# Two-layer trunk with three-branch mixing, convolutional feed-forward and RMS norms

A Trainium2 kernel in Tile, and a series of changes to it. Each change is traced through the code, then its result is given.

The kernel keeps the eight [128, 512] blocks of the residual in `X` and runs two layers, each a `mixing` (spatial gate, window pooling, decay-masked attention) followed by an `ffn` in two halves. Weights stream through `Weights`, which loads up to three slots ahead into five-slot pools, and each fp32 operand of a large matmul is split into a rounded `hi` and a remainder `lo` so that three matmuls, or two on stacked halves in `scores`, recover most of the precision. Norms accumulate squares as `X` is updated, and `rsqrt` refines a table square root by one Newton step. Most intermediate tiles share the tag `u` of the pool `units`, and all matmul outputs share eight PSUM banks. Semaphore waits are derived from the accesses to each tile, and slots are reused once every reader of the old tile has finished.

## The inputs

The reference program's inputs, by name, type and shape:

~~~text
x: float32 [1, 512, 1024]
norm1_g: float32 [2, 1024]
w_in: float32 [2, 1024, 2816]
a_vnorm_g: float32 [2, 256]
a_ws: float32 [2, 4, 128, 128]
a_bs: float32 [2, 4, 128]
b_w: float32 [2, 4, 64, 64]
b_scale: float32 [2, 256]
c_norm_g: float32 [2, 512]
w_out: float32 [2, 1024, 1024]
norm2_g: float32 [2, 1024]
w_up: float32 [2, 1024, 5632]
conv_w: float32 [2, 3, 5632]
conv_b: float32 [2, 5632]
w_down: float32 [2, 2816, 1024]
final_g: float32 [1024]
~~~

## The kernel

This version passes the check below.

~~~python
from contextlib import ExitStack
import numpy as np
import concourse.bass as bass
import concourse.tile as tile
from concourse import mybir
from concourse._compat import with_exitstack
from concourse.masks import make_identity
F32 = mybir.dt.float32
F32R = mybir.dt.float32r
AF = mybir.ActivationFunctionType
ALU = mybir.AluOpType
AX = mybir.AxisListType
P = 128
D = 1024
T = 512
DEPTH = 2
KT = D // P
NT = T // P
AW = 256
CW = 512
HEADS = 8
DH = 64
CHUNK = 64
DFF = 2816
FT = DFF // P
NHALF = 2
FH = FT // NHALF
WINS = (2, 4, 8, 16)
EPS = 1e-6
C_N1, C_N2, C_VG, C_BS, C_CG, C_CW, C_CB = 0, 8, 16, 18, 20, 24, 24 + 3 * 2 * FT
LC = C_CB + 2 * FT
C_FG = DEPTH * LC
NV = C_FG + KT
SLOTS_PER_LAYER = 96
LOOK = 3
class Weights:
    def __init__(self, tc, ctx, wflat):
        self.nc = tc.nc
        self.w = wflat
        self.raw_pool = ctx.enter_context(tc.tile_pool(name="wraw", bufs=5))
        self.hi_pool = ctx.enter_context(tc.tile_pool(name="whi", bufs=LOOK + 2))
        self.lo_pool = ctx.enter_context(tc.tile_pool(name="wlo", bufs=LOOK + 2))
        self.n = DEPTH * SLOTS_PER_LAYER
        self.next = 0
        self.slots = {}
    def first(self, load_x):
        nc = self.nc
        for s in range(4):
            raw = self.raw_pool.tile([P, 2, T], F32, tag="raw", name=f"wr{s}")
            hi = self.hi_pool.tile([P, 2, T], F32R, tag="hi", name=f"wh{s}")
            lo = self.lo_pool.tile([P, 2, T], F32R, tag="lo", name=f"wl{s}")
            for i in range(2):
                r = raw[:, i]
                nc.sync.dma_start(out=r, in_=self.w[s, :, i * T : (i + 1) * T])
                load_x(2 * s + i)
                nc.scalar.copy(hi[:, i], r)
                nc.vector.tensor_tensor(out=lo[:, i], in0=r, in1=hi[:, i].bitcast(F32), op=ALU.subtract)
            self.slots[s] = tuple(t.rearrange("p a (b c) -> p (a b) c", c=P) for t in (hi, lo))
        self.next = 4
    def _emit(self, s):
        nc = self.nc
        src = self.raw_pool.tile([P, KT, P], F32, tag="raw", name=f"wr{s}")
        nc.sync.dma_start(out=src, in_=self.w[s].rearrange("p (k c) -> p k c", k=KT))
        hi = self.hi_pool.tile([P, KT, P], F32R, tag="hi", name=f"wh{s}")
        lo = self.lo_pool.tile([P, KT, P], F32R, tag="lo", name=f"wl{s}")
        nc.scalar.copy(hi, src)
        nc.vector.tensor_tensor(out=lo, in0=src, in1=hi.bitcast(F32), op=ALU.subtract)
        self.slots[s] = (hi, lo)
        self.slots.pop(s - LOOK - 2, None)
    def get(self, s):
        while self.next < min(self.n, s + LOOK + 1):
            self._emit(self.next)
            self.next += 1
        return self.slots[s]
@with_exitstack
def trunk(ctx: ExitStack, tc: tile.TileContext, xT, wflat, vec, ws_t, bias_t, bw, rope, dmask, cnt, sel, out):
    nc = tc.nc
    cp = ctx.enter_context(tc.tile_pool(name="const", bufs=1))
    lp = ctx.enter_context(tc.tile_pool(name="layer", bufs=1))
    up = ctx.enter_context(tc.tile_pool(name="units", bufs=45))
    pp = ctx.enter_context(tc.tile_pool(name="padded", bufs=4))
    sp = ctx.enter_context(tc.tile_pool(name="small", bufs=4))
    qsp = ctx.enter_context(tc.tile_pool(name="qs", bufs=4))
    psp = ctx.enter_context(tc.tile_pool(name="ps", bufs=8, space=bass.MemoryType.PSUM))
    W = Weights(tc, ctx, wflat)
    def U(name, dt=F32, cols=T):
        return up.tile([P, cols], dt, tag="u", name=name)
    def PS(name):
        return psp.tile([P, T], F32, tag="ps", name=name)
    def f(ap):
        return ap.bitcast(F32)
    def split(src, name, cols=T):
        hi = U(name + "h", F32R, cols)
        lo = U(name + "l", F32R, cols)
        nc.scalar.copy(hi, src)
        nc.vector.tensor_tensor(out=lo, in0=src, in1=f(hi), op=ALU.subtract)
        return hi, lo
    X = []
    vecs = cp.tile([P, NV], F32, name="vecs")
    ident = cp.tile([P, P], F32, name="ident")
    make_identity(nc, ident)
    ones = cp.tile([P, 1], F32, name="ones")
    nc.vector.memset(ones, 1.0)
    eps = cp.tile([P, 1], F32, name="eps")
    nc.vector.memset(eps, EPS)
    selt = cp.tile([P, 2], F32, name="selt")
    nc.gpsimd.dma_start(out=selt, in_=sel)
    cntt = cp.tile([P, 2, 17], F32, name="cntt")
    nc.gpsimd.dma_start(out=cntt, in_=cnt)
    dmp = ctx.enter_context(tc.tile_pool(name="dm", bufs=3))
    def rsqrt(src, n, scale, name):
        m = sp.tile([P, n], F32, tag="rm", name=name + "m")
        nc.vector.tensor_scalar(out=m, in0=src, scalar1=-0.5 * scale, scalar2=-0.5 * EPS, op0=ALU.mult, op1=ALU.add)
        r0 = sp.tile([P, n], F32, tag="r0", name=name + "a")
        nc.scalar.activation(out=r0, in_=src, func=AF.Sqrt, scale=scale, bias=eps)
        nc.vector.reciprocal(r0, r0)
        nc.vector.tensor_tensor(out=m, in0=m, in1=r0, op=ALU.mult)
        nc.vector.tensor_tensor(out=m, in0=m, in1=r0, op=ALU.mult)
        r = sp.tile([P, n], F32, tag="rr", name=name + "r")
        nc.vector.scalar_tensor_tensor(out=r, in0=m, scalar=1.5, in1=r0, op0=ALU.add, op1=ALU.mult)
        return r
    class Norm:
        def __init__(self, name, col):
            self.name, self.col = name, col
            self.h, self.l = [], []
            self.s = None
        def feed(self, k, parts=True):
            n = f"{self.name}_{k}"
            if parts:
                g = vecs[:, self.col + k : self.col + k + 1]
                hi = U(n + "h", F32R)
                lo = U(n + "l", F32R)
                nc.scalar.activation(out=hi, in_=X[k], func=AF.Identity, scale=g)
                nc.vector.scalar_tensor_tensor(out=lo, in0=X[k], scalar=g, in1=f(hi), op0=ALU.mult, op1=ALU.subtract)
                self.h.append(hi)
                self.l.append(lo)
            sq = U(n + "q")
            nc.scalar.activation(out=sq, in_=X[k], func=AF.Square)
            if k == 0:
                self.s = sq
            elif k == KT - 1:
                self.last = sq
            else:
                nc.vector.tensor_tensor(out=self.s, in0=self.s, in1=sq, op=ALU.add)
        def stats(self):
            n = self.name
            ss = PS(n + "ss")
            for b in range(NT):
                bs = slice(b * P, (b + 1) * P)
                nc.tensor.matmul(ss[:, b : b + 1], self.s[:, bs], ones, start=True, stop=False)
                nc.tensor.matmul(ss[:, b : b + 1], self.last[:, bs], ones, start=False, stop=True)
            self.tok = rsqrt(ss[:, :NT], NT, 1.0 / D, n)
        def spread(self, copy=True):
            n = self.name
            rb = PS(n + "rb")
            for b in range(NT):
                nc.tensor.matmul(
                    rb[:, b * P : (b + 1) * P],
                    self.tok[:, b : b + 1].to_broadcast([P, P]),
                    ident,
                    start=True,
                    stop=True,
                )
            self.bc = rb
            if copy:
                self.bc = U(n + "bc")
                nc.scalar.copy(self.bc, rb)
    def mm3(ps, wt, k, xh, xl, first, last):
        hi, lo = wt
        nc.tensor.matmul(ps, hi[:, k, :], xh, start=first, stop=False)
        nc.tensor.matmul(ps, hi[:, k, :], xl, start=False, stop=False)
        nc.tensor.matmul(ps, lo[:, k, :], xh, start=False, stop=last)
    def proj(name, s, hs, ls, order=range(KT)):
        wt = W.get(s)
        ps = PS(name)
        order = list(order)
        for i, k in enumerate(order):
            mm3(ps, wt, k, hs[k], ls[k], i == 0, i == KT - 1)
        return ps
    def token_proj(name, s0, nslots, ncols, hs, ls):
        per = D // ncols
        pack = T // ncols
        full = [PS(f"{name}{b}") for b in range(NT // pack)]
        banks = [full[b // pack][:, (b % pack) * ncols : (b % pack + 1) * ncols] for b in range(NT)]
        for i in range(nslots):
            hi, lo = W.get(s0 + i)
            hi = hi.rearrange("p k c -> p (k c)").rearrange("p (k c) -> p k c", c=ncols)
            lo = lo.rearrange("p k c -> p (k c)").rearrange("p (k c) -> p k c", c=ncols)
            for kk in range(per):
                k = i * per + kk
                for b in range(NT):
                    o = banks[b]
                    bs = slice(b * P, (b + 1) * P)
                    nc.tensor.matmul(o, hs[k][:, bs], hi[:, kk, :], start=k == 0 and b % pack == 0, stop=False)
                    nc.tensor.matmul(o, hs[k][:, bs], lo[:, kk, :], start=False, stop=False)
                    nc.tensor.matmul(o, ls[k][:, bs], hi[:, kk, :], start=False, stop=k == KT - 1 and b % pack == pack - 1)
        return banks
    def mixing(l, nm, nxt):
        base = l * SLOTS_PER_LAYER
        vc = l * LC
        hs, ls = nm.h, nm.l
        def col(c):
            return vecs[:, vc + c : vc + c + 1]
        wst = lp.tile([P, 4, P], F32, tag="wst", name=f"wst{l}")
        nc.gpsimd.dma_start(out=wst, in_=ws_t[l])
        nc.gpsimd.memset(wst[CHUNK:P, :, 0:CHUNK], 0.0)
        bit = lp.tile([P, 2, P], F32, tag="bit", name=f"bit{l}")
        nc.gpsimd.dma_start(out=bit, in_=bias_t[l])
        bwt = lp.tile([P, 2, P], F32, tag="bwt", name=f"bwt{l}")
        nc.gpsimd.dma_start(out=bwt, in_=bw[l])
        cosr, sinr = U(f"cos{l}"), U(f"sin{l}")
        nc.gpsimd.dma_start(out=cosr, in_=rope[0])
        nc.gpsimd.dma_start(out=sinr, in_=rope[1])
        vb = token_proj(f"v{l}_", base, 4, CW, hs, ls)
        nm.stats()
        V = []
        def v_begin():
            for b in range(NT):
                vf = U(f"vf{l}_{b}")
                nc.scalar.activation(out=vf, in_=vb[b], func=AF.Identity, scale=nm.tok[:, b : b + 1])
                V.append(vf)
        def v_center(bs):
            mus = []
            for b in bs:
                mu = sp.tile([P, HEADS], F32, tag="mu", name=f"mu{l}_{b}")
                mus.append(mu)
                nc.vector.reduce_sum(mu, V[b].rearrange("p (h e) -> p h e", h=HEADS), axis=AX.X)
            for b, mu in zip(bs, mus):
                nc.vector.tensor_scalar(out=mu, in0=mu, scalar1=1.0 / DH, scalar2=None, op0=ALU.mult)
            for b, mu in zip(bs, mus):
                v3 = V[b].rearrange("p (h e) -> p h e", h=HEADS)
                nc.vector.tensor_tensor(
                    out=v3, in0=v3, in1=mu.unsqueeze(2).to_broadcast([P, HEADS, DH]), op=ALU.subtract
                )
            for b in bs:
                V[b] = split(V[b], f"V{l}_{b}")
        def rotated(name, ps):
            t, w = U(name + "t"), U(name + "w")
            nc.vector.tensor_tensor(out=t, in0=ps, in1=cosr, op=ALU.mult)
            for i in range(4):
                j = i ^ 1
                nc.scalar.copy(w[32 * i : 32 * i + 32], ps[32 * j : 32 * j + 32])
            nc.vector.tensor_tensor(out=w, in0=w, in1=sinr, op=ALU.mult)
            nc.vector.tensor_tensor(out=t, in0=t, in1=w, op=ALU.add)
            return t
        halves = (slice(0, DH), slice(DH, P))
        QS = {}
        def q(p):
            ps = proj(f"q{l}_{p}", base + 4 + 3 * p, hs, ls)
            if p == 0:
                nm.spread()
                nc.vector.tensor_tensor(out=cosr, in0=cosr, in1=nm.bc, op=ALU.mult)
                nc.vector.tensor_tensor(out=sinr, in0=sinr, in1=nm.bc, op=ALU.mult)
                v_begin()
            t = rotated(f"rq{l}_{p}", ps)
            qs = [qsp.tile([P, 2, T], F32R, tag="qs", name=f"qs{l}_{p}_{o}") for o in range(2)]
            for o in range(2):
                a, b = halves[o], halves[1 - o]
                nc.scalar.copy(qs[o][a, 0], t[a])
                nc.vector.tensor_tensor(out=qs[o][a, 1], in0=t[a], in1=f(qs[o])[a, 0], op=ALU.subtract)
                nc.gpsimd.dma_start(out=f(qs[o])[b], in_=f(qs[o])[a])
            QS[p] = qs
        def k(p):
            qs = QS.pop(p)
            t = rotated(f"rk{l}_{p}", proj(f"k{l}_{p}", base + 5 + 3 * p, hs, ls))
            for o in range(2):
                a, b = halves[o], halves[1 - o]
                ks = U(f"ks{l}_{p}_{o}", F32R)
                nc.scalar.copy(ks[a], t[a])
                nc.vector.tensor_tensor(out=ks[b], in0=t[a], in1=f(ks)[a], op=ALU.subtract)
                stacks[2 * p + o] = qs[o], ks
        stacks = {}
        S = {}
        y_sb = {}
        yn = {}
        def scores(h):
            qs, ks = stacks.pop(h)
            dmt = dmp.tile([P, P + T], F32, tag="dm", name=f"dm{l}_{h}")
            nc.sync.dma_start(out=dmt, in_=dmask[h])
            res = []
            for i, blocks in enumerate((((0, 0, 512, 0),), ((1, 128, 384, 0),), ((3, 256, 256, 0), (2, 256, 256, 256)))):
                ps = PS(f"sc{l}_{h}_{i}")
                n = 0
                for j, t0, w, o in blocks:
                    js = slice(j * P, (j + 1) * P)
                    nc.tensor.matmul(ps[:, o : o + w], ks[:, js], qs[:, 0, t0 : t0 + w], start=True, stop=False)
                    nc.tensor.matmul(ps[:, o : o + w], ks[:, js], qs[:, 1, t0 : t0 + w], start=False, stop=True)
                    n = o + w
                sf = U(f"sf{l}_{h}_{i}", F32, n)
                if i < 2:
                    nc.vector.tensor_tensor(out=sf, in0=ps[:, :n], in1=dmt[:, P : P + n], op=ALU.mult)
                else:
                    nc.vector.tensor_tensor(
                        out=sf.rearrange("p (a t) -> p a t", a=2),
                        in0=ps.rearrange("p (a t) -> p a t", a=2),
                        in1=bass.AP(tensor=dmt.tensor, offset=dmt.offset, ap=[dmt.ap[0], [P, 2], [1, 256]]),
                        op=ALU.mult,
                    )
                res.append(split(sf, f"S{l}_{h}_{i}", n))
            S[h] = res
        def ymix(h):
            s = S.pop(h)
            ps = PS(f"y{l}_{h}")
            todo = ((0, 0, 0, 512, 0), (1, 1, 128, 384, 0), (2, 2, 256, 256, 256), (3, 2, 256, 256, 0))
            cs = slice(h * DH, (h + 1) * DH)
            for j, i, t0, w, o in todo:
                sh, sl = s[i]
                vh, vl = V[j]
                dst = ps[:DH, t0 : t0 + w]
                nc.tensor.matmul(dst, vh[:, cs], sh[:, o : o + w], start=j == 0, stop=False)
                nc.tensor.matmul(dst, vh[:, cs], sl[:, o : o + w], start=False, stop=False)
                nc.tensor.matmul(dst, vl[:, cs], sh[:, o : o + w], start=False, stop=j == 3)
            p, odd = divmod(h, 2)
            if not odd:
                y_sb[p] = U(f"ysb{l}_{p}")
            nc.scalar.copy(y_sb[p][odd * DH : odd * DH + DH], ps[:DH])
            if odd:
                ysq[p] = U(f"ysq{l}_{p}")
                nc.scalar.activation(out=ysq[p], in_=y_sb[p], func=AF.Square)
        ysq = {}
        yr = {}
        def yvar(p):
            sq = ysq.pop(p)
            vps = PS(f"yv{l}_{p}")
            for b in range(NT):
                nc.tensor.matmul(vps[:, 2 * b : 2 * b + 2], sq[:, b * P : (b + 1) * P], selt, start=True, stop=True)
            yr[p] = rsqrt(vps[:, : 2 * NT], 2 * NT, 1.0 / DH, f"yr{l}_{p}")
        def ycat(p):
            r = yr.pop(p)
            rb = PS(f"yb{l}_{p}")
            for b in range(NT):
                for o in range(2):
                    nc.tensor.matmul(
                        rb[o * DH : o * DH + DH, b * P : (b + 1) * P],
                        r[:, 2 * b + o : 2 * b + o + 1].to_broadcast([P, DH]),
                        ident,
                        start=True,
                        stop=True,
                    )
            y = y_sb.pop(p)
            nc.vector.scalar_tensor_tensor(out=y, in0=y, scalar=col(C_CG + p), in1=rb, op0=ALU.mult, op1=ALU.mult)
            g = yn.pop(p)
            nc.vector.tensor_tensor(out=g, in0=g, in1=y, op=ALU.mult)
            cat[4 + p] = split(g, f"c{l}_{4 + p}")
        cat = [None] * KT
        def gate(p):
            ps = proj(f"g{l}_{p}", base + 6 + 3 * p, hs, ls)
            g = U(f"gs{l}_{p}")
            nc.vector.tensor_tensor(out=g, in0=ps, in1=nm.bc, op=ALU.mult)
            nc.scalar.activation(out=g, in_=g, func=AF.Silu)
            yn[p] = g
        def pool(i):
            ps = proj(f"xb{l}_{i}", base + 18 + i, hs, ls)
            PAD = 16
            def padded(n):
                t = pp.tile([P, PAD + T], F32, tag="pad", name=f"{n}{l}_{i}")
                nc.gpsimd.memset(t[:, :PAD], 0.0)
                return t
            xb = padded("xbp")
            nc.vector.tensor_tensor(out=xb[:, PAD:], in0=ps, in1=nm.bc, op=ALU.mult)
            pooled = U(f"pl{l}_{i}")
            cur, win = xb, 1
            while win < WINS[2 * i + 1]:
                nxt_s = padded(f"s{win}_")
                a, b = cur[:, PAD:], cur[:, PAD - win : PAD + T - win]
                if 2 * win < WINS[2 * i + 1]:
                    nc.vector.tensor_tensor(out=nxt_s[:, PAD:], in0=a, in1=b, op=ALU.add)
                else:
                    nc.vector.scalar_tensor_tensor(
                        out=nxt_s[:, PAD:], in0=b, scalar=selt[:, 1:2], in1=a, op0=ALU.mult, op1=ALU.add
                    )
                cur, win = nxt_s, 2 * win
            nc.vector.scalar_tensor_tensor(
                out=pooled, in0=cur[:, PAD:], scalar=cntt[:, i, 16:17], in1=xb[:, PAD:], op0=ALU.mult, op1=ALU.subtract
            )
            edge = sp.tile([P, 16], F32, tag="edge", name=f"edge{l}_{i}")
            nc.vector.tensor_tensor(out=edge, in0=cur[:, PAD : PAD + 16], in1=cntt[:, i, :16], op=ALU.mult)
            nc.vector.tensor_tensor(out=pooled[:, :16], in0=edge, in1=xb[:, PAD : PAD + 16], op=ALU.subtract)
            return pooled
        def poolmap(i, pooled):
            mp = PS(f"bm{l}_{i}")
            nc.tensor.matmul(mp, bwt[:, i, :], pooled, start=True, stop=True)
            yb = U(f"yb{l}_{i}")
            nc.scalar.activation(out=yb, in_=mp, func=AF.Identity, scale=col(C_BS + i))
            cat[2 + i] = split(yb, f"c{l}_{2 + i}")
        def va_begin():
            ab = token_proj(f"va{l}_", base + 16, 2, AW, hs, ls)
            sv = sp.tile([P, NT], F32, tag="sv", name=f"sv{l}")
            va = []
            for b in range(NT):
                v = U(f"va{l}_{b}", F32, AW)
                nc.scalar.activation(out=v, in_=ab[b], func=AF.Gelu_apprx_tanh, scale=nm.tok[:, b : b + 1])
                junk = U(f"vj{l}_{b}", F32, AW)
                nc.scalar.activation(out=junk, in_=v, func=AF.Square, accum_out=sv[:, b : b + 1])
                va.append(v)
            rv = rsqrt(sv, NT, 1.0 / AW, f"rv{l}")
            for b in range(NT):
                nc.vector.tensor_scalar(out=va[b], in0=va[b], scalar1=rv[:, b : b + 1], scalar2=None, op0=ALU.mult)
            return va
        def spatial(va):
            gp = [PS(f"sg{l}_{i}") for i in range(2)]
            for b in range(NT):
                for h in range(4):
                    nc.tensor.matmul(
                        gp[h // 2][(h % 2) * DH : (h % 2) * DH + DH, b * P : (b + 1) * P],
                        va[b][:, h * DH : (h + 1) * DH],
                        wst[:, h, :],
                        start=True,
                        stop=True,
                    )
            res = []
            for i in range(2):
                o = U(f"sgo{l}_{i}")
                nc.vector.scalar_tensor_tensor(
                    out=o.rearrange("p (b t) -> p b t", b=NT),
                    in0=gp[i].rearrange("p (b t) -> p b t", b=NT),
                    scalar=col(C_VG + i),
                    in1=bit[:, i, :].unsqueeze(1).to_broadcast([P, NT, P]),
                    op0=ALU.mult,
                    op1=ALU.add,
                )
                res.append(o)
            return res
        def acat(i, o):
            ps = proj(f"u{l}_{i}", base + 20 + i, hs, ls)
            u = U(f"us{l}_{i}")
            nc.vector.tensor_tensor(out=u, in0=ps, in1=nm.bc, op=ALU.mult)
            nc.scalar.activation(out=u, in_=u, func=AF.Gelu_apprx_tanh)
            nc.vector.tensor_tensor(out=u, in0=u, in1=o, op=ALU.mult)
            cat[i] = split(u, f"c{l}_{i}")
        q(0)
        k(0)
        gate(0)
        v_center((0, 1))
        q(1)
        scores(0)
        v_center((2, 3))
        k(1)
        scores(1)
        gate(1)
        ymix(0)
        q(2)
        scores(2)
        ymix(1)
        k(2)
        scores(3)
        gate(2)
        yvar(0)
        ymix(2)
        q(3)
        scores(4)
        ymix(3)
        ycat(0)
        k(3)
        scores(5)
        gate(3)
        yvar(1)
        ymix(4)
        va = va_begin()
        scores(6)
        ymix(5)
        ycat(1)
        p0 = pool(0)
        scores(7)
        ymix(6)
        yvar(2)
        p1 = pool(1)
        ymix(7)
        ycat(2)
        sg = spatial(va)
        acat(0, sg[0])
        poolmap(0, p0)
        yvar(3)
        acat(1, sg[1])
        poolmap(1, p1)
        ycat(3)
        ch, cl = [c[0] for c in cat], [c[1] for c in cat]
        order = (4, 5, 6, 2, 0, 1, 3, 7)
        banks = {}
        def oproj(m, a, b):
            if m not in banks:
                banks[m] = PS(f"o{l}_{m}")
            wt = W.get(base + 22 + m)
            for i in range(a, b):
                k = order[i]
                mm3(banks[m], wt, k, ch[k], cl[k], i == 0, i == KT - 1)
        oproj(0, 0, KT - 2)
        oproj(1, 0, KT - 2)
        for m in range(KT):
            oproj(m, KT - 2 if m < 2 else 0, KT)
            ps = banks[m]
            nc.vector.tensor_tensor(out=X[m], in0=X[m], in1=ps, op=ALU.add)
            nxt.feed(m)
    def ffn(l, nm, nxt, parts):
        base = l * SLOTS_PER_LAYER + 30
        vc = l * LC
        hs, ls = nm.h, nm.l
        s = base
        up_ps = [proj(f"up{l}_0_0", s, hs, ls)]
        nm.stats()
        up_ps.append(proj(f"up{l}_0_1", s + 1, hs, ls))
        nm.spread()
        for hf in range(NHALF):
            G = []
            for j in range(hf * FH, hf * FH + FH):
                c2 = []
                for which in range(2):
                    n = f"{l}_{j}_{which}"
                    ps = up_ps.pop(0) if up_ps else proj("up" + n, s, hs, ls)
                    s += 1
                    t = which * FT + j
                    w = [vecs[:, vc + C_CW + i * 2 * FT + t : vc + C_CW + i * 2 * FT + t + 1] for i in range(3)]
                    u = U("uu" + n)
                    nc.vector.tensor_tensor(out=u, in0=ps, in1=nm.bc, op=ALU.mult)
                    c = U("cc" + n)
                    nc.scalar.activation(
                        out=c, in_=u, func=AF.Identity, scale=w[2], bias=vecs[:, vc + C_CB + t : vc + C_CB + t + 1]
                    )
                    for d in (1, 2):
                        nc.vector.scalar_tensor_tensor(
                            out=c[:, d:], in0=u[:, : T - d], scalar=w[2 - d], in1=c[:, d:], op0=ALU.mult, op1=ALU.add
                        )
                    if which == 0:
                        nc.scalar.activation(out=c, in_=c, func=AF.Silu)
                    c2.append(c)
                nc.vector.tensor_tensor(out=c2[0], in0=c2[0], in1=c2[1], op=ALU.mult)
                G.append(split(c2[0], f"G{l}_{j}"))
            if hf == NHALF - 1:
                warm = sp.tile([P, 1], F32, tag="warm", name=f"warm{l}")
                nc.scalar.activation(out=warm, in_=eps, func=AF.Sqrt)
            for m in range(KT):
                ps = PS(f"dn{l}_{hf}_{m}")
                for k in range(FH):
                    i = m * FH + k
                    mm3(ps, W.get(s + i // KT), i % KT, G[k][0], G[k][1], k == 0, k == FH - 1)
                nc.vector.tensor_tensor(out=X[m], in0=X[m], in1=ps, op=ALU.add)
                if hf == NHALF - 1:
                    nxt.feed(m, parts)
            s += FH
    nm = Norm("n1_0", C_N1)
    nc.scalar.dma_start(out=vecs, in_=vec)
    def load_x(k):
        xt = cp.tile([P, T], F32, name=f"x{k}")
        nc.sync.dma_start(out=xt, in_=xT[k])
        X.append(xt)
        nm.feed(k)
    W.first(load_x)
    for l in range(DEPTH):
        n2 = Norm(f"n2_{l}", l * LC + C_N2)
        mixing(l, nm, n2)
        last = l == DEPTH - 1
        nm = Norm(f"n1_{l + 1}", C_FG if last else (l + 1) * LC + C_N1)
        ffn(l, n2, nm, not last)
    xg = []
    for k in range(2):
        xg.append(U(f"xg{k}"))
        nc.scalar.activation(out=xg[k], in_=X[k], func=AF.Identity, scale=vecs[:, C_FG + k : C_FG + k + 1])
    nm.stats()
    nm.spread(copy=False)
    rb = nm.bc
    bc = U("fbc")
    nc.scalar.copy(bc, rb)
    for k in reversed(range(KT)):
        o = U(f"fin{k}")
        if k < 2:
            nc.gpsimd.tensor_tensor(out=o, in0=xg[k], in1=bc, op=ALU.mult)
        else:
            nc.vector.scalar_tensor_tensor(
                out=o, in0=X[k], scalar=vecs[:, C_FG + k : C_FG + k + 1], in1=rb, op0=ALU.mult, op1=ALU.mult
            )
        nc.sync.dma_start(out=out[k], in_=o)
def _tables():
    f = np.float32
    half = DH // 2
    inv = f(10000.0) ** (-np.arange(half, dtype=f) / f(half))
    ang = (np.arange(T, dtype=f)[:, None] * inv[None, :]).astype(f)
    c, s = np.cos(ang).T, np.sin(ang).T
    rope = np.stack([np.tile(c, (4, 1)), np.tile(np.concatenate([-s, s]), (2, 1))]).astype(f)
    lg = np.log1p(-np.exp2(-5.0 - np.arange(HEADS, dtype=np.float64)))
    s = np.arange(P)[:, None]
    t = np.arange(T)[None, :]
    ok = (s // CHUNK) <= (t // CHUNK)
    dm = np.where(ok[None], np.exp(lg[:, None, None] * np.abs(t - s)[None]) * DH**-0.5, 0.0)
    dmask = np.concatenate([np.zeros((HEADS, P, P)), dm], axis=2).astype(f)
    cnt = np.zeros((P, 2, 17), f)
    for i in range(2):
        for p in range(P):
            w = WINS[2 * i + p // DH]
            cnt[p, i, :16] = 1.0 / np.minimum(np.arange(16) + 1, w)
            cnt[p, i, 16] = 1.0 / w
    sel = np.zeros((P, 2), f)
    sel[:DH, 0] = 1.0
    sel[DH:, 1] = 1.0
    return rope, dmask, cnt, sel
def _pack_weights(w_in, w_out, w_up, w_down):
    slots = []
    def cols(w, idx):
        n = len(idx)
        return w[:, idx].reshape(-1, P, n).transpose(1, 0, 2)
    r = np.arange
    for l in range(DEPTH):
        w = w_in[l]
        v = cols(w, 1792 + r(CW))
        slots += [v[:, 2 * i : 2 * i + 2].reshape(P, D) for i in range(4)]
        for p in range(4):
            slots += [cols(w, b + p * P + r(P)).reshape(P, D) for b in (768, 1280, 2304)]
        va = cols(w, AW + r(AW))
        slots += [va[:, 4 * i : 4 * i + 4].reshape(P, D) for i in range(2)]
        slots += [cols(w, 512 + p * P + r(P)).reshape(P, D) for p in range(2)]
        slots += [cols(w, p * P + r(P)).reshape(P, D) for p in range(2)]
        slots += [cols(w_out[l], m * P + r(P)).reshape(P, D) for m in range(KT)]
        for hf in range(NHALF):
            for j in range(hf * FH, hf * FH + FH):
                slots += [cols(w_up[l], which * DFF + j * P + r(P)).reshape(P, D) for which in range(2)]
            d = w_down[l][hf * FH * P : (hf + 1) * FH * P]
            d = d.reshape(FH, P, KT, P).transpose(1, 2, 0, 3).reshape(P, FH, D)
            slots += [d[:, i] for i in range(FH)]
    return np.stack(slots)
def kernel(**inputs):
    import concourse.bacc as _bacc
    from concourse.bass_utils import run_bass_kernel_spmd as _run
    a = {k: np.asarray(v) for k, v in inputs.items()}
    def c(v):
        return v.reshape(-1, P).T
    vec = []
    for l in range(DEPTH):
        vec += [c(a["norm1_g"][l]), c(a["norm2_g"][l]), c(a["a_vnorm_g"][l]), c(a["b_scale"][l]), c(a["c_norm_g"][l])]
        vec += [c(a["conv_w"][l, i]) for i in range(3)] + [c(a["conv_b"][l])]
    vec.append(c(a["final_g"]))
    rope, dmask, cnt, sel = _tables()
    bias_t = np.repeat(a["a_bs"].reshape(DEPTH, 2, 2, 1, P), DH, axis=3).reshape(DEPTH, 2, P, P).transpose(0, 2, 1, 3)
    bw = np.zeros((DEPTH, P, 2, P), a["b_w"].dtype)
    for g in range(4):
        o = (g % 2) * DH
        bw[:, o : o + DH, g // 2, o : o + DH] = a["b_w"][:, g]
    arrays = {
        "xT": a["x"][0].T.reshape(KT, P, T),
        "wflat": _pack_weights(a["w_in"], a["w_out"], a["w_up"], a["w_down"]),
        "vec": np.concatenate(vec, axis=1),
        "ws_t": a["a_ws"].transpose(0, 3, 1, 2),
        "bias_t": bias_t,
        "bw": bw,
        "rope": rope,
        "dmask": dmask,
        "cnt": cnt,
        "sel": sel,
    }
    nc = _bacc.Bacc("TRN2", target_bir_lowering=False, num_devices=1)
    feed, args = {}, []
    for name, v in arrays.items():
        v = np.ascontiguousarray(v)
        feed[f"in_{name}_dram"] = v
        args.append(nc.dram_tensor(f"in_{name}_dram", v.shape, mybir.dt.from_np(v.dtype), kind="ExternalInput").ap())
    args.append(nc.dram_tensor("out_0_dram", (KT, P, T), F32, kind="ExternalOutput").ap())
    with tile.TileContext(nc) as tc:
        trunk(tc, *args)
    r = _run(nc, [feed], core_ids=[0])
    y = r.results[0]["out_0_dram"]
    return np.ascontiguousarray(y.reshape(D, T).T)[None]
~~~

## The check

Each version is built for the chip and then run in the instruction-level simulator with its race detector on. The run must end, and the outputs must be finite and agree with the reference within bounds. A version can fail by a data race (a PSUM bank conflict among them), a semaphore race, a deadlock, NaN or inf, wrong values, a read of memory that it has not written, or a refusal by the build. The simulator fills memory that was never written with NaN and refuses most reads of bytes that still belong to an earlier tile. Tile gives a tile its slot at its first write; tiles of one tag take their slots in the order in which the code first writes them, while other ready work may be reordered; a deadlock over slots is found when the kernel is built.

## Change 1, to the kernel above

~~~diff
--- before.py
+++ after.py
@@ -141,7 +141,7 @@
             elif k == KT - 1:
                 self.last = sq
             else:
-                nc.vector.tensor_tensor(out=self.s, in0=self.s, in1=sq, op=ALU.add)
+                nc.gpsimd.tensor_tensor(out=self.s, in0=self.s, in1=sq, op=ALU.add)
         def stats(self):
             n = self.name
             ss = PS(n + "ss")
~~~

The change moves the running sum of squares in `Norm.feed`, the add of `sq` into `self.s`, from the vector engine to GPSIMD. Two things are to be checked: whether `self.s` and `sq` both lie in memory that GPSIMD can read and write, and whether each add into `self.s` is ordered after the Square that writes `sq` and before the matmuls in `stats` that read `self.s`.

`self.s` is the `sq` of `k == 0`, and every `sq` comes from `sq = U(n + "q")`, an F32 tile of the pool `units`, which is opened without `space=`; only `psp` asks for PSUM. The Trainium skill's page "PSUM — Partial Sum Buffer" says that GPSIMD has no path to PSUM. Here both inputs and the output lie in SBUF, so GPSIMD can execute the add.

`nc.scalar.activation(out=sq, in_=X[k], func=AF.Square)` writes each `sq`, and the adds for k = 1 to 6 read it and rewrite `self.s`. Writer and reader name the same tile, so each add waits on its Square by semaphore. The four matmuls on `self.s[:, bs]` in `stats` follow all six adds in the code and wait the same way. Every add spans 128 partitions, and by the Trainium skill's "GPSIMD Engine Reference" a core serves a fixed 16 of them, so each core reads back only its own sums. Square remains the first write of each `sq` tile, so the slot order is unchanged.

Verdict: it passes the check.

Result: the version passed the check.

## Change 2, on top of change 1

~~~diff
--- before.py
+++ after.py
@@ -110,7 +110,7 @@
     dmp = ctx.enter_context(tc.tile_pool(name="dm", bufs=3))
     def rsqrt(src, n, scale, name):
         m = sp.tile([P, n], F32, tag="rm", name=name + "m")
-        nc.vector.tensor_scalar(out=m, in0=src, scalar1=-0.5 * scale, scalar2=-0.5 * EPS, op0=ALU.mult, op1=ALU.add)
+        nc.vector.tensor_scalar(out=m, in0=src, scalar1=scale, scalar2=EPS, op0=ALU.mult, op1=ALU.add)
         r0 = sp.tile([P, n], F32, tag="r0", name=name + "a")
         nc.scalar.activation(out=r0, in_=src, func=AF.Sqrt, scale=scale, bias=eps)
         nc.vector.reciprocal(r0, r0)
@@ -246,7 +246,7 @@
         halves = (slice(0, DH), slice(DH, P))
         QS = {}
         def q(p):
-            ps = proj(f"q{l}_{p}", base + 4 + 3 * p, hs, ls)
+            ps = proj(f"q{l}_{p}", base + 4 + 2 * p, hs, ls)
             if p == 0:
                 nm.spread()
                 nc.vector.tensor_tensor(out=cosr, in0=cosr, in1=nm.bc, op=ALU.mult)
@@ -262,7 +262,7 @@
             QS[p] = qs
         def k(p):
             qs = QS.pop(p)
-            t = rotated(f"rk{l}_{p}", proj(f"k{l}_{p}", base + 5 + 3 * p, hs, ls))
+            t = rotated(f"rk{l}_{p}", proj(f"k{l}_{p}", base + 5 + 2 * p, hs, ls))
             for o in range(2):
                 a, b = halves[o], halves[1 - o]
                 ks = U(f"ks{l}_{p}_{o}", F32R)
@@ -344,7 +344,7 @@
             cat[4 + p] = split(g, f"c{l}_{4 + p}")
         cat = [None] * KT
         def gate(p):
-            ps = proj(f"g{l}_{p}", base + 6 + 3 * p, hs, ls)
+            ps = proj(f"g{l}_{p}", base + 12 + p, hs, ls)
             g = U(f"gs{l}_{p}")
             nc.vector.tensor_tensor(out=g, in0=ps, in1=nm.bc, op=ALU.mult)
             nc.scalar.activation(out=g, in_=g, func=AF.Silu)
@@ -359,23 +359,25 @@
             xb = padded("xbp")
             nc.vector.tensor_tensor(out=xb[:, PAD:], in0=ps, in1=nm.bc, op=ALU.mult)
             pooled = U(f"pl{l}_{i}")
-            cur, win = xb, 1
-            while win < WINS[2 * i + 1]:
-                nxt_s = padded(f"s{win}_")
-                a, b = cur[:, PAD:], cur[:, PAD - win : PAD + T - win]
-                if 2 * win < WINS[2 * i + 1]:
-                    nc.vector.tensor_tensor(out=nxt_s[:, PAD:], in0=a, in1=b, op=ALU.add)
-                else:
+            prev, win, g = xb, 1, 0
+            while g < 2:
+                cur = padded(f"s{win}_")
+                lo = 0 if g == 0 else DH
+                nc.vector.tensor_tensor(
+                    out=cur[lo:P, PAD:], in0=prev[lo:P, PAD:], in1=prev[lo:P, PAD - win : PAD + T - win], op=ALU.add
+                )
+                win *= 2
+                if win == WINS[2 * i + g]:
+                    r = slice(g * DH, (g + 1) * DH)
                     nc.vector.scalar_tensor_tensor(
-                        out=nxt_s[:, PAD:], in0=b, scalar=selt[:, 1:2], in1=a, op0=ALU.mult, op1=ALU.add
+                        out=pooled[r], in0=cur[r, PAD:], scalar=cntt[r, i, 16:17], in1=xb[r, PAD:],
+                        op0=ALU.mult, op1=ALU.subtract,
                     )
-                cur, win = nxt_s, 2 * win
-            nc.vector.scalar_tensor_tensor(
-                out=pooled, in0=cur[:, PAD:], scalar=cntt[:, i, 16:17], in1=xb[:, PAD:], op0=ALU.mult, op1=ALU.subtract
-            )
-            edge = sp.tile([P, 16], F32, tag="edge", name=f"edge{l}_{i}")
-            nc.vector.tensor_tensor(out=edge, in0=cur[:, PAD : PAD + 16], in1=cntt[:, i, :16], op=ALU.mult)
-            nc.vector.tensor_tensor(out=pooled[:, :16], in0=edge, in1=xb[:, PAD : PAD + 16], op=ALU.subtract)
+                    e = sp.tile([P, 16], F32, tag="edge", name=f"edge{l}_{i}{g}")
+                    nc.vector.tensor_tensor(out=e[r], in0=cur[r, PAD : PAD + 16], in1=cntt[r, i, :16], op=ALU.mult)
+                    nc.vector.tensor_tensor(out=pooled[r, :16], in0=e[r], in1=xb[r, PAD : PAD + 16], op=ALU.subtract)
+                    g += 1
+                prev = cur
             return pooled
         def poolmap(i, pooled):
             mp = PS(f"bm{l}_{i}")
@@ -430,52 +432,52 @@
             cat[i] = split(u, f"c{l}_{i}")
         q(0)
         k(0)
-        gate(0)
         v_center((0, 1))
         q(1)
-        scores(0)
         v_center((2, 3))
         k(1)
+        scores(0)
+        q(2)
         scores(1)
+        k(2)
+        ymix(0)
+        scores(2)
+        q(3)
+        ymix(1)
+        scores(3)
+        k(3)
+        ymix(2)
+        scores(4)
+        gate(0)
+        ymix(3)
+        scores(5)
         gate(1)
-        ymix(0)
-        q(2)
-        scores(2)
-        ymix(1)
-        k(2)
-        scores(3)
+        yvar(0)
+        ymix(4)
+        scores(6)
         gate(2)
-        yvar(0)
-        ymix(2)
-        q(3)
-        scores(4)
-        ymix(3)
         ycat(0)
-        k(3)
-        scores(5)
+        ymix(5)
+        scores(7)
         gate(3)
         yvar(1)
-        ymix(4)
+        ymix(6)
         va = va_begin()
-        scores(6)
-        ymix(5)
         ycat(1)
+        ymix(7)
         p0 = pool(0)
-        scores(7)
-        ymix(6)
         yvar(2)
         p1 = pool(1)
-        ymix(7)
         ycat(2)
+        yvar(3)
         sg = spatial(va)
         acat(0, sg[0])
         poolmap(0, p0)
-        yvar(3)
+        ycat(3)
         acat(1, sg[1])
         poolmap(1, p1)
-        ycat(3)
         ch, cl = [c[0] for c in cat], [c[1] for c in cat]
-        order = (4, 5, 6, 2, 0, 1, 3, 7)
+        order = (4, 5, 6, 2, 7, 0, 3, 1)
         banks = {}
         def oproj(m, a, b):
             if m not in banks:
@@ -603,7 +605,8 @@
         v = cols(w, 1792 + r(CW))
         slots += [v[:, 2 * i : 2 * i + 2].reshape(P, D) for i in range(4)]
         for p in range(4):
-            slots += [cols(w, b + p * P + r(P)).reshape(P, D) for b in (768, 1280, 2304)]
+            slots += [cols(w, b + p * P + r(P)).reshape(P, D) for b in (768, 1280)]
+        slots += [cols(w, 2304 + p * P + r(P)).reshape(P, D) for p in range(4)]
         va = cols(w, AW + r(AW))
         slots += [va[:, 4 * i : 4 * i + 4].reshape(P, D) for i in range(2)]
         slots += [cols(w, 512 + p * P + r(P)).reshape(P, D) for p in range(2)]
~~~

The change drops the -0.5 factor from the first step of `rsqrt`, rewrites `pool` by partition halves, repacks the q, k and gate weight slots, and reorders the `mixing` calls and `order`. Two things are to be checked: whether the last step of `rsqrt` turns the new `m` into the reciprocal root, and whether the four `qs` slots serve `q` and `scores` in the new order.

In `rsqrt`, write v for scale·src + EPS. The first step now leaves v in `m`, and `r0` is the reciprocal of the root of v. Two multiplications by `r0` bring `m` to v·r0², which is 1 up to the table's error. The last step still has `scalar=1.5`, `op0=ALU.add` and `op1=ALU.mult`, so r = (1 + 1.5)·r0 = 2.5·r0. The Newton factor is 1.5 - 0.5·v·r0², which is 1.

`q(0)` and `q(1)` fill the four `qs` slots. `scores(0)` frees the first before `q(2)`; the second tile of `q(2)` needs `scores(1)`, which stands later. The matmuls of `scores(1)` need the `ks` of `k(0)` and PSUM banks, nothing from the waiting copy, so they move ahead and free it. `q(3)` stands the same way to `scores(3)`. The slots serve.

Every norm therefore scales by 2.5. The final one puts that factor into `rb`, and each output token leaves at 2.5 times its normalised size.

Verdict: it gives wrong values.

Result: the version gave wrong values.

~~~text
output 0 (1, 512, 1024): relative error 1.918e+00 (under 2e-2 is asked for); farthest at (0, 205, 570): 11.009716033935547 for 1.2471357583999634
~~~

## Change 3, to the kernel above

~~~diff
--- before.py
+++ after.py
@@ -110,7 +110,7 @@
     dmp = ctx.enter_context(tc.tile_pool(name="dm", bufs=3))
     def rsqrt(src, n, scale, name):
         m = sp.tile([P, n], F32, tag="rm", name=name + "m")
-        nc.vector.tensor_scalar(out=m, in0=src, scalar1=-0.5 * scale, scalar2=-0.5 * EPS, op0=ALU.mult, op1=ALU.add)
+        nc.vector.tensor_scalar(out=m, in0=src, scalar1=scale, scalar2=EPS, op0=ALU.mult, op1=ALU.add)
         r0 = sp.tile([P, n], F32, tag="r0", name=name + "a")
         nc.scalar.activation(out=r0, in_=src, func=AF.Sqrt, scale=scale, bias=eps)
         nc.vector.reciprocal(r0, r0)
~~~

The change makes the first step of `rsqrt` compute `m` as the scaled source plus `EPS`, without the factor -0.5, and leaves the later steps as they were. Two things are to be checked: whether adding 1.5 to the final `m` gives the Newton factor by which `r0` must be multiplied, and whether `m` and `r0` are formed from the same scaled source and epsilon.

The last instruction of `rsqrt` is unchanged: `in0=m, scalar=1.5, in1=r0, op0=ALU.add, op1=ALU.mult`, which gives r = (m + 1.5)·r0. With v standing for scale·src + EPS, the Newton step for a reciprocal root is r0·(1.5 - 0.5·v·r0²), so the sum is right only if `m` arrives as -0.5·v·r0². No later line supplies a factor of -0.5: the two `tensor_tensor` steps only multiply by `r0`.

The first step sets `m` to `scale`·src + `EPS`. The activation takes the root with `scale=scale, bias=eps`, and the tile `eps` is filled by `nc.vector.memset(eps, EPS)`. Source, scale and epsilon agree, so `m` becomes v·r0² = 1, up to the table's error. The factor is then 1 + 1.5 = 2.5 in place of 1.5 - 0.5 = 1.

All calls are affected: the token norms, `yvar` and `va_begin`. In the last norm `nm.tok` is 2.5 times too large, `spread` carries it into `rb`, and every output block is multiplied by it.

Verdict: it gives wrong values.

Result: the version gave wrong values.

~~~text
output 0 (1, 512, 1024): relative error 1.918e+00 (under 2e-2 is asked for); farthest at (0, 205, 570): 11.00971794128418 for 1.2471357583999634
~~~

## Change 4, to the kernel above

~~~diff
--- before.py
+++ after.py
@@ -110,14 +110,15 @@
     dmp = ctx.enter_context(tc.tile_pool(name="dm", bufs=3))
     def rsqrt(src, n, scale, name):
         m = sp.tile([P, n], F32, tag="rm", name=name + "m")
-        nc.vector.tensor_scalar(out=m, in0=src, scalar1=-0.5 * scale, scalar2=-0.5 * EPS, op0=ALU.mult, op1=ALU.add)
+        nc.vector.tensor_scalar(out=m, in0=src, scalar1=scale, scalar2=EPS, op0=ALU.mult, op1=ALU.add)
         r0 = sp.tile([P, n], F32, tag="r0", name=name + "a")
         nc.scalar.activation(out=r0, in_=src, func=AF.Sqrt, scale=scale, bias=eps)
         nc.vector.reciprocal(r0, r0)
         nc.vector.tensor_tensor(out=m, in0=m, in1=r0, op=ALU.mult)
         nc.vector.tensor_tensor(out=m, in0=m, in1=r0, op=ALU.mult)
+        nc.vector.tensor_scalar(out=m, in0=m, scalar1=-0.5, scalar2=1.5, op0=ALU.mult, op1=ALU.add)
         r = sp.tile([P, n], F32, tag="rr", name=name + "r")
-        nc.vector.scalar_tensor_tensor(out=r, in0=m, scalar=1.5, in1=r0, op0=ALU.add, op1=ALU.mult)
+        nc.vector.tensor_tensor(out=r, in0=r0, in1=m, op=ALU.mult)
         return r
     class Norm:
         def __init__(self, name, col):
@@ -359,23 +360,25 @@
             xb = padded("xbp")
             nc.vector.tensor_tensor(out=xb[:, PAD:], in0=ps, in1=nm.bc, op=ALU.mult)
             pooled = U(f"pl{l}_{i}")
-            cur, win = xb, 1
-            while win < WINS[2 * i + 1]:
-                nxt_s = padded(f"s{win}_")
-                a, b = cur[:, PAD:], cur[:, PAD - win : PAD + T - win]
-                if 2 * win < WINS[2 * i + 1]:
-                    nc.vector.tensor_tensor(out=nxt_s[:, PAD:], in0=a, in1=b, op=ALU.add)
-                else:
+            prev, win, g = xb, 1, 0
+            while g < 2:
+                cur = padded(f"s{win}_")
+                lo = 0 if g == 0 else DH
+                nc.vector.tensor_tensor(
+                    out=cur[lo:P, PAD:], in0=prev[lo:P, PAD:], in1=prev[lo:P, PAD - win : PAD + T - win], op=ALU.add
+                )
+                win *= 2
+                if win == WINS[2 * i + g]:
+                    r = slice(g * DH, (g + 1) * DH)
                     nc.vector.scalar_tensor_tensor(
-                        out=nxt_s[:, PAD:], in0=b, scalar=selt[:, 1:2], in1=a, op0=ALU.mult, op1=ALU.add
+                        out=pooled[r], in0=cur[r, PAD:], scalar=cntt[r, i, 16:17], in1=xb[r, PAD:],
+                        op0=ALU.mult, op1=ALU.subtract,
                     )
-                cur, win = nxt_s, 2 * win
-            nc.vector.scalar_tensor_tensor(
-                out=pooled, in0=cur[:, PAD:], scalar=cntt[:, i, 16:17], in1=xb[:, PAD:], op0=ALU.mult, op1=ALU.subtract
-            )
-            edge = sp.tile([P, 16], F32, tag="edge", name=f"edge{l}_{i}")
-            nc.vector.tensor_tensor(out=edge, in0=cur[:, PAD : PAD + 16], in1=cntt[:, i, :16], op=ALU.mult)
-            nc.vector.tensor_tensor(out=pooled[:, :16], in0=edge, in1=xb[:, PAD : PAD + 16], op=ALU.subtract)
+                    e = sp.tile([P, 16], F32, tag="edge", name=f"edge{l}_{i}{g}")
+                    nc.vector.tensor_tensor(out=e[r], in0=cur[r, PAD : PAD + 16], in1=cntt[r, i, :16], op=ALU.mult)
+                    nc.vector.tensor_tensor(out=pooled[r, :16], in0=e[r], in1=xb[r, PAD : PAD + 16], op=ALU.subtract)
+                    g += 1
+                prev = cur
             return pooled
         def poolmap(i, pooled):
             mp = PS(f"bm{l}_{i}")
~~~

The change moves the -0.5 factor in `rsqrt` into a separate later step and rewrites `pool` to finish each 64-partition half at its own window. Two things are to be checked: whether every row and column of `pooled` comes from written rows of `cur` at the window `cntt` expects, and whether the steps on `m` yield the Newton factor that multiplies `r0`.

`WINS` is `(2, 4, 8, 16)`. In `pool(0)` the first add covers 128 rows and reaches window 2, finishing rows 0 to 63; the second, with `lo` = 64, reaches 4. In `pool(1)` three full adds reach 8, and a fourth on rows 64 to 127 reaches 16. Every add reads rows of `prev` that a full add or `xb` wrote, and the largest shift, 8, stays inside the 16 zeroed columns. The last `cur` lacks rows 0 to 63, but only `r` = 64 to 127 is read. `cntt` holds 1/w for the same halves, and the edge step rewrites columns 0 to 15. Inputs of one instruction share start partition 0 or 64, as the Trainium skill's page "VectorE: DVE Perf Modes" requires.

In `rsqrt`, `m` starts as v = scale·src + EPS, and `r0` is the reciprocal root of that same v. Two products give v·r0². The added step makes it 1.5 - 0.5·v·r0², and the last line multiplies by `r0`. That is the Newton step, applied with its factor once.

Verdict: it passes the check.

Result: the version passed the check.

## Change 5, on top of change 4

~~~diff
--- before.py
+++ after.py
@@ -110,7 +110,7 @@
     dmp = ctx.enter_context(tc.tile_pool(name="dm", bufs=3))
     def rsqrt(src, n, scale, name):
         m = sp.tile([P, n], F32, tag="rm", name=name + "m")
-        nc.vector.tensor_scalar(out=m, in0=src, scalar1=scale, scalar2=EPS, op0=ALU.mult, op1=ALU.add)
+        nc.vector.tensor_scalar(out=m, in0=src, scalar1=-0.5 * scale, scalar2=-0.5 * EPS, op0=ALU.mult, op1=ALU.add)
         r0 = sp.tile([P, n], F32, tag="r0", name=name + "a")
         nc.scalar.activation(out=r0, in_=src, func=AF.Sqrt, scale=scale, bias=eps)
         nc.vector.reciprocal(r0, r0)
~~~

The change puts the factor -0.5 into the first `tensor_scalar` of `rsqrt` and leaves the later steps, including the one that applies -0.5 and 1.5, unchanged. Two things are to be checked: whether `m` and `r0` are formed from the same scaled source and epsilon, and whether the final `m` equals the Newton factor by which `r0` must be multiplied.

The first step now computes -0.5·`scale`·src - 0.5·`EPS`. The Sqrt activation takes `scale=scale, bias=eps`, with `eps` set to `EPS`, and the reciprocal makes `r0`. With v = scale·src + EPS, `m` starts as -0.5·v and `r0` is the reciprocal root of v. Both come from the same source and the same epsilon, so this place holds up to the constant.

Two products by `r0` take `m` to -0.5·v·r0², which is -0.5 up to the table's error. The version it starts from then runs `nc.vector.tensor_scalar(out=m, in0=m, scalar1=-0.5, scalar2=1.5, op0=ALU.mult, op1=ALU.add)`, which this diff leaves in place. It gives (-0.5)·(-0.5) + 1.5 = 1.75, where the Newton factor is 1.5 - 0.5 = 1. The factor -0.5 is applied twice and its sign is lost.

`r` becomes 1.75·r0 in every norm. The final `nm.tok` carries the 1.75 through `spread` into `rb`, so every output block is scaled by it.

Verdict: it gives wrong values.

Result: the version gave wrong values.

~~~text
output 0 (1, 512, 1024): relative error 1.094e+00 (under 2e-2 is asked for); farthest at (0, 205, 570): 6.843006134033203 for 1.2471357583999634
~~~

## Change 6, to the kernel above

~~~diff
--- before.py
+++ after.py
@@ -77,7 +77,7 @@
     nc = tc.nc
     cp = ctx.enter_context(tc.tile_pool(name="const", bufs=1))
     lp = ctx.enter_context(tc.tile_pool(name="layer", bufs=1))
-    up = ctx.enter_context(tc.tile_pool(name="units", bufs=45))
+    up = ctx.enter_context(tc.tile_pool(name="units", bufs=39))
     pp = ctx.enter_context(tc.tile_pool(name="padded", bufs=4))
     sp = ctx.enter_context(tc.tile_pool(name="small", bufs=4))
     qsp = ctx.enter_context(tc.tile_pool(name="qs", bufs=4))
~~~

The change lowers the number of slots in the `units` pool, which all tiles of tag `u` share, from 45 to 39. Two things are to be checked: whether the `u` tiles that `mixing` holds live at once, with those it must write next, fit 39 slots, and whether those in the first half of `ffn`, with `hs`, `ls`, `nm.bc` and `G` live, fit as well.

At `scores(6)` in the first `mixing`, the `u` tiles that must stay are 16 of `hs` and `ls`, 1 `nm.bc`, 8 of `V`, 3 gates, 2 of `cat[4]`, 1 `y_sb[2]` and 4 `va`: 35. One `sf` with its `hi` and `lo` makes 38. Earlier `S` tiles, the `ks` of `k(3)` and `y_sb[1]` leave through steps of `ymix`, `scores` and `ycat(1)` that need a PSUM bank and no `u` slot. This point fits 39.

In the first half of `ffn`, `FH` is 11. At j = 10, `hs` and `ls` hold 16, `nm.bc` 1, ten `G` pairs 20, the first `c` 1 and the second `u` 1: 39. The second `c` is the 40th. Its first write reads that `u`, so `u` cannot leave.

The second half still reads `hs`, `ls` and `nm.bc`. A `G` tile leaves after all eight down outputs. Matmuls run ahead, but k = 10 of m = 0 to 4 is i = 10, 21, 32, 43, 54, so weight slots s+1, s+2, s+4, s+5, s+6 fill the five `hi` slots. Output m = 7 starts at s+9. Those five wait for `G[10]`, which waits for `c`.

Verdict: it deadlocks.

Result: the version deadlocked.

~~~text
DeadlockException: Deadlock detected!
Tile dm1_3_5276 (needed by I-5277, InstDMACopy from kernel.py::279) is waiting for a slot of tag 'dm' of pool 'dm' (bufs=3); all of that tag's slots are held by dm1_0_4962, dm1_1_5055, dm1_2_5183.
Tile s1_1_1_5962 (needed by I-5963, InstMemset from kernel.py::357) is waiting for a slot of tag 'pad' of pool 'padded' (bufs=4); all of that tag's slots are held by s1_1_0_5857, s2_1_0_5860, xbp1_0_5853, xbp1_1_5958.
[cut]
~~~

## Change 7, on top of change 4

~~~diff
--- before.py
+++ after.py
@@ -110,15 +110,14 @@
     dmp = ctx.enter_context(tc.tile_pool(name="dm", bufs=3))
     def rsqrt(src, n, scale, name):
         m = sp.tile([P, n], F32, tag="rm", name=name + "m")
-        nc.vector.tensor_scalar(out=m, in0=src, scalar1=scale, scalar2=EPS, op0=ALU.mult, op1=ALU.add)
+        nc.vector.tensor_scalar(out=m, in0=src, scalar1=-0.5 * scale, scalar2=-0.5 * EPS, op0=ALU.mult, op1=ALU.add)
         r0 = sp.tile([P, n], F32, tag="r0", name=name + "a")
         nc.scalar.activation(out=r0, in_=src, func=AF.Sqrt, scale=scale, bias=eps)
         nc.vector.reciprocal(r0, r0)
         nc.vector.tensor_tensor(out=m, in0=m, in1=r0, op=ALU.mult)
         nc.vector.tensor_tensor(out=m, in0=m, in1=r0, op=ALU.mult)
-        nc.vector.tensor_scalar(out=m, in0=m, scalar1=-0.5, scalar2=1.5, op0=ALU.mult, op1=ALU.add)
         r = sp.tile([P, n], F32, tag="rr", name=name + "r")
-        nc.vector.tensor_tensor(out=r, in0=r0, in1=m, op=ALU.mult)
+        nc.vector.scalar_tensor_tensor(out=r, in0=m, scalar=1.5, in1=r0, op0=ALU.add, op1=ALU.mult)
         return r
     class Norm:
         def __init__(self, name, col):
~~~

The change applies the factor -0.5 in the first step of `rsqrt`, removes the separate `tensor_scalar` on `m`, and forms `r` in one `scalar_tensor_tensor`. Two things are to be checked: whether `m` plus 1.5 equals the Newton factor after both multiplications by `r0`, and whether the fused instruction's operand order multiplies that sum by the same `r0`.

Let v be scale·src + EPS. The first step sets `m` to `-0.5 * scale` times the source plus `-0.5 * EPS`, which is -0.5·v. The activation with `scale=scale, bias=eps`, followed by the reciprocal, makes `r0` the reciprocal root of the same v. The two `tensor_tensor` products that remain bring `m` to -0.5·v·r0². With the separate `tensor_scalar` gone, the factor -0.5 enters once, and m + 1.5 is 1.5 - 0.5·v·r0². That is the Newton factor.

The fused line has `in0=m, scalar=1.5, in1=r0, op0=ALU.add, op1=ALU.mult`. The first operation joins `in0` with the scalar and the second joins that with `in1`, the order on which `Norm.feed` relies for X·g minus `hi`. The line gives (m + 1.5)·r0.

`r0` is last written by `nc.vector.reciprocal(r0, r0)`, before both products, so all three uses read one value. `m`, `r0` and `r` are separate `sp` tiles of tags `rm`, `r0` and `rr`, so writing `r` overwrites neither input.

Verdict: it passes the check.

Result: the version passed the check.
